# Re-planning where the vector engine runs the top-k rounds of query tile 3 among projection steps, index logits and attention heads

A Trainium2 kernel in raw Bass, reviewed for correctness before it was run.

## The reference

~~~python
import jax, jax.numpy as jnp
from jax import lax
import numpy as np
D_MODEL = 1024
BATCH = 1
SEQ = 1024
DEPTH = 2
N_HEADS_A = 8
HEAD_DIM = 64
WIDTH_A = N_HEADS_A * HEAD_DIM
N_IDX_HEADS = 8
IDX_DIM = 32
TOPK_MAX = 256
Q_BLOCK = 128
IDX_SCALE = (N_IDX_HEADS ** -0.5) * (IDX_DIM ** -0.5)
N_GROUPS_B = 8
GROUP_DIM_B = 64
WIDTH_B = N_GROUPS_B * GROUP_DIM_B
CHUNK = 128
IN_SPLITS = (WIDTH_A, HEAD_DIM, HEAD_DIM, N_IDX_HEADS * IDX_DIM, IDX_DIM, N_IDX_HEADS, WIDTH_B, WIDTH_B)
IN_WIDTH = WIDTH_A + 2 * HEAD_DIM + N_IDX_HEADS * IDX_DIM + IDX_DIM + N_IDX_HEADS + 2 * WIDTH_B
CONV_WIDTH = 31
D_FF = 4 * D_MODEL
ROPE_THETA = 10000.0
EPS = 1e-6
N_EVEN = (DEPTH + 1) // 2
N_ODD = DEPTH // 2
kernel_name = "hybrid_dsa_gmlp_conformer_block"
def rms_norm(x, g):
    xf = x.astype(jnp.float32)
    y = xf * lax.rsqrt(jnp.mean(xf * xf, axis=-1, keepdims=True) + EPS)
    return (y * g.astype(jnp.float32)).astype(x.dtype)
def rope(x, positions):
    d = x.shape[-1]
    half = d // 2
    inv_freq = ROPE_THETA ** (-jnp.arange(half, dtype=jnp.float32) * 2.0 / d)
    ang = positions.astype(jnp.float32)[..., None] * inv_freq
    cos = jnp.cos(ang)[:, :, None, :]
    sin = jnp.sin(ang)[:, :, None, :]
    xf = x.astype(jnp.float32)
    x1, x2 = xf[..., :half], xf[..., half:]
    out = jnp.concatenate([x1 * cos - x2 * sin, x2 * cos + x1 * sin], axis=-1)
    return out.astype(x.dtype)
def split_columns(z, sizes):
    outs, start = [], 0
    for s in sizes:
        outs.append(z[..., start:start + s])
        start += s
    return outs
def dsa_attention(q, k, v, qi, ki, wi):
    B, S = q.shape[0], q.shape[1]
    topk = min(TOPK_MAX, S // 4)
    nb = S // Q_BLOCK
    key_pos = jnp.arange(S)
    ki32 = ki.astype(jnp.float32)
    def to_blocks(a):
        return a.reshape((B, nb, Q_BLOCK) + a.shape[2:]).swapaxes(0, 1)
    def block_fn(args):
        blk, qb, qib, wib = args
        t = blk * Q_BLOCK + jnp.arange(Q_BLOCK)
        causal = key_pos[None, :] <= t[:, None]
        logits = jnp.einsum('bqhe,bse->bqhs', qib.astype(jnp.float32), ki32)
        score = jnp.einsum('bqh,bqhs->bqs', wib.astype(jnp.float32), jax.nn.relu(logits))
        score = jnp.where(causal[None], score, -jnp.inf)
        _, idx = lax.top_k(score, topk)
        k_sel = jax.vmap(lambda kk, ii: kk[ii])(k, idx)
        v_sel = jax.vmap(lambda vv, ii: vv[ii])(v, idx)
        valid = idx <= t[None, :, None]
        att = jnp.einsum('bqhd,bqkd->bqhk', qb.astype(jnp.float32),
                         k_sel.astype(jnp.float32)) * (HEAD_DIM ** -0.5)
        att = jnp.where(valid[:, :, None, :], att, -jnp.inf)
        p = jax.nn.softmax(att, axis=-1)
        out = jnp.einsum('bqhk,bqkd->bqhd', p, v_sel.astype(jnp.float32))
        return out.astype(qb.dtype)
    out = lax.map(block_fn, (jnp.arange(nb), to_blocks(q), to_blocks(qi), to_blocks(wi)))
    return out.swapaxes(0, 1).reshape(B, S, -1)
def spatial_gating(uv, g_v, w_s, b_s):
    B, S = uv.shape[0], uv.shape[1]
    u, vv = uv[..., :WIDTH_B], uv[..., WIDTH_B:]
    vv = rms_norm(vv, g_v)
    vv = vv.reshape(B, S // CHUNK, CHUNK, N_GROUPS_B, GROUP_DIM_B)
    w = w_s * jnp.tril(jnp.ones((CHUNK, CHUNK), dtype=w_s.dtype))[None]
    sv = jnp.einsum('gij,bcjgd->bcigd', w, vv) + b_s.T[None, None, :, :, None]
    return u * sv.reshape(B, S, WIDTH_B)
def even_layer(x, positions, g_norm, w_in, g_q, g_k, g_kidx, g_vb, w_s, b_s, w_out):
    B, S, _ = x.shape
    h = rms_norm(x, g_norm)
    z = h @ w_in
    q, k, v, qi, ki, wi, u, vb = split_columns(z, IN_SPLITS)
    q = rope(rms_norm(q.reshape(B, S, N_HEADS_A, HEAD_DIM), g_q), positions)
    k = rope(rms_norm(k, g_k)[:, :, None, :], positions)[:, :, 0]
    qi = rope(qi.reshape(B, S, N_IDX_HEADS, IDX_DIM), positions)
    ki = rope(rms_norm(ki, g_kidx)[:, :, None, :], positions)[:, :, 0]
    wi = wi * IDX_SCALE
    a_out = dsa_attention(q, k, v, qi, ki, wi)
    b_out = spatial_gating(jax.nn.gelu(jnp.concatenate([u, vb], axis=-1)), g_vb, w_s, b_s)
    return x + jnp.concatenate([a_out, b_out], axis=-1) @ w_out
def odd_layer(x, g_norm, w_pw1, w_dw, b_dw, g_conv, w_pw2):
    h = rms_norm(x, g_norm)
    z = h @ w_pw1
    y = z[..., :D_MODEL] * jax.nn.sigmoid(z[..., D_MODEL:])
    y = lax.conv_general_dilated(
        y, w_dw[:, None, :].astype(y.dtype), window_strides=(1,),
        padding=[(CONV_WIDTH - 1, 0)], dimension_numbers=('NWC', 'WIO', 'NWC'),
        feature_group_count=D_MODEL) + b_dw
    y = jax.nn.silu(rms_norm(y, g_conv))
    return x + y @ w_pw2
def channel_mixer(x, g_norm, w1, w2):
    h = rms_norm(x, g_norm)
    return x + jnp.square(jax.nn.relu(h @ w1)) @ w2
def setup_inputs(seed: int = 0) -> dict:
    key = jax.random.key(seed)
    ks = jax.random.split(key, 24)
    f32 = jnp.float32
    nrm = lambda k, shape, scale: jax.random.normal(k, shape, f32) * scale
    gain = lambda k, shape: 1.0 + 0.05 * jax.random.normal(k, shape, f32)
    x = jax.random.normal(ks[0], (BATCH, SEQ, D_MODEL), f32)
    offs = jax.random.randint(ks[1], (BATCH, 1), 0, 1024, dtype=jnp.int32)
    positions = (offs + jnp.arange(SEQ, dtype=jnp.int32)[None, :]).astype(jnp.int32)
    return {
        "x": x,
        "positions": positions,
        "ev_g_norm": gain(ks[2], (N_EVEN, D_MODEL)),
        "ev_w_in": nrm(ks[3], (N_EVEN, D_MODEL, IN_WIDTH), D_MODEL ** -0.5),
        "ev_g_q": gain(ks[4], (N_EVEN, HEAD_DIM)),
        "ev_g_k": gain(ks[5], (N_EVEN, HEAD_DIM)),
        "ev_g_kidx": gain(ks[6], (N_EVEN, IDX_DIM)),
        "ev_g_vb": gain(ks[7], (N_EVEN, WIDTH_B)),
        "ev_w_s": nrm(ks[8], (N_EVEN, N_GROUPS_B, CHUNK, CHUNK), 0.5 * CHUNK ** -0.5),
        "ev_b_s": 1.0 + nrm(ks[9], (N_EVEN, N_GROUPS_B, CHUNK), 0.05),
        "ev_w_out": nrm(ks[10], (N_EVEN, WIDTH_A + WIDTH_B, D_MODEL), (WIDTH_A + WIDTH_B) ** -0.5),
        "od_g_norm": gain(ks[11], (N_ODD, D_MODEL)),
        "od_w_pw1": nrm(ks[12], (N_ODD, D_MODEL, 2 * D_MODEL), D_MODEL ** -0.5),
        "od_w_dw": nrm(ks[13], (N_ODD, CONV_WIDTH, D_MODEL), CONV_WIDTH ** -0.5),
        "od_b_dw": nrm(ks[14], (N_ODD, D_MODEL), 0.01),
        "od_g_conv": gain(ks[15], (N_ODD, D_MODEL)),
        "od_w_pw2": nrm(ks[16], (N_ODD, D_MODEL, D_MODEL), D_MODEL ** -0.5),
        "ff_g_norm": gain(ks[17], (DEPTH, D_MODEL)),
        "ff_w1": nrm(ks[18], (DEPTH, D_MODEL, D_FF), D_MODEL ** -0.5),
        "ff_w2": nrm(ks[19], (DEPTH, D_FF, D_MODEL), 0.5 * D_FF ** -0.5),
    }
def reference(x, positions, ev_g_norm, ev_w_in, ev_g_q, ev_g_k, ev_g_kidx, ev_g_vb,
              ev_w_s, ev_b_s, ev_w_out, od_g_norm, od_w_pw1, od_w_dw, od_b_dw,
              od_g_conv, od_w_pw2, ff_g_norm, ff_w1, ff_w2):
    for layer in range(DEPTH):
        i = layer // 2
        if layer % 2 == 0:
            x = even_layer(x, positions, ev_g_norm[i], ev_w_in[i], ev_g_q[i], ev_g_k[i],
                           ev_g_kidx[i], ev_g_vb[i], ev_w_s[i], ev_b_s[i], ev_w_out[i])
        else:
            x = odd_layer(x, od_g_norm[i], od_w_pw1[i], od_w_dw[i], od_b_dw[i],
                          od_g_conv[i], od_w_pw2[i])
        x = channel_mixer(x, ff_g_norm[layer], ff_w1[layer], ff_w2[layer])
    return x
_drawn_inputs = setup_inputs
def setup_inputs(seed=0):
    import zlib
    import numpy as np
    out = dict(_drawn_inputs(seed))
    spreads = {}
    factors = {'ev_g_q': 8.0,
     'ev_g_k': 8.0,
     'ev_g_kidx': 5.064,
     'ev_g_vb': 7.143,
     'od_b_dw': 6.855,
     'ev_b_s': 4.107,
     'od_g_norm': 3.249,
     'od_g_conv': 3.043}
    for name, (base, spread) in spreads.items():
        noise = np.random.default_rng([zlib.crc32(name.encode()), seed]).standard_normal(out[name].shape)
        drawn = base * np.exp(spread * noise) if base else spread * noise
        out[name] = __import__('jax').numpy.asarray(drawn.astype(out[name].dtype))
    for name, factor in factors.items():
        out[name] = (out[name] * factor).astype(out[name].dtype)
    return out
~~~

## The kernel before

This version passed the check below.

Parts that the change does not touch are left out, as marked.

~~~python
from contextlib import ExitStack
import numpy as np
import concourse.bass as bass
from concourse import mybir
ALU = mybir.AluOpType
ACT = mybir.ActivationFunctionType
F32 = mybir.dt.float32
F32R = mybir.dt.float32r
I32 = mybir.dt.int32
AX_X = mybir.AxisListType.X
P = 128
SEQ = 1024
D = 1024
KT = D // P
HALF = 512
HT = HALF // P
HEADS, HD = 8, 64
IH, ID = 8, 32
TOPK = 256
ROUNDS = TOPK // 8
GROUPS, GD = 8, 64
IDX_SCALE = (IH ** -0.5) * (ID ** -0.5)
CONV = 31
EPS = 1e-6
K0, QI0, WI0, V0 = 0, 96, 352, 360
KH = HD // 2 + ID // 2
C0 = 424
CHUNK_COLS = [C0, 512, 512, 512]
KV, QC, UC, VC = range(4)
ORDER = ((KV, QC, UC, VC), (KV, UC, VC, QC))
NSTEP = 32
NEG = -1e30
TAKEN = -3e38
G_EV, G_FF0, G_OD, G_CONV, G_FF1, B_DW = range(6)
ZB = 16
WOUT, FF0, PW1, PW2, FF1 = ZB, ZB + 8, ZB + 72, ZB + 88, ZB + 96
EARLY = (2, 3, 6, 7)
SOLO = 2
NBLOCK = ZB + 160
STAGES = [("wout", 0, WOUT, 8), ("ff0", 0, FF0, 64), ("wout", 1, WOUT, 8), ("pw1", 0, PW1, 16),
          ("ff0", 1, FF0, 64), ("pw1", 1, PW1, 16),
          ("pw2", 0, PW2, 8), ("ff1", 0, FF1, 16 * SOLO), ("pw2", 1, PW2, 8), ("ff1", 1, FF1, 16 * SOLO)]
FIRST = {}
_n = 0
for _name, _half, _block, _count in STAGES:
    FIRST[_name, _half] = _n
    _n += _count
NUNIT = _n
AHEAD = 3
NORM_AT, Q_AT = (3, 2), 6
CAT_AT = ((2, 5), (1, 4))
LAST_CAT_AT = 7
def cats_at(half, a):
    t, h = a // 8, a % 8
    found = [(t - 1, g) for g in range(2) if h == CAT_AT[half][g] and t % 4]
    if h == LAST_CAT_AT and t % 4 == 3:
        found.append((t, 0))
    return found
IN_FLIGHT = (4, 2)
KEYS_TURN = {(5, 3): 0, (6, 1): 1, (6, 7): 2, (7, 6): 3, (19, 1): 4, (20, 1): 5, (21, 1): 6, (22, 1): 7}
QI_TURN = {(7, 2): 2, (8, 6): 3, (20, 7): 4, (24, 0): 5}
LOGIT_PLAN = {8: 4, 9: 4, 10: 4, 11: 4, **{at: 3 for at in range(21, 31)}, 31: 2}
LATE = 6
QI_LATE = {25: 6, 27: 7}
TOPK_PLAN = {11: 1, 12: 1, 13: 1, 14: 1, 15: 1, 18: 1, 24: 1, 25: 1}
TOPK_BESIDE = (12, 13, 14, 15, 20, 21, 22, 23)
LEFT_OUT = P // 8
assert sum(TOPK_PLAN.values()) + len(TOPK_BESIDE) == LEFT_OUT
TOPK_ALONE = (26, 26, 27, 27, 28, 29, 30)
TOPK_HEADS = (16, 18, 21)
STEPS_01 = 2 * (LEFT_OUT + ROUNDS)
X_SQUARES = {9: (0, 1), 10: (2, 3, 4), 11: (5, 6, 7)}
SPATIAL_AT = {(14, -1): 0, (15, -1): 1, (16, -1): 2, (19, -1): 3, (26, 0): 4, (27, 2): 5, (28, 2): 6, (29, -1): 7}
Q_FIRST = (29, -1)
SLOTS_AT = {(29, 2): 0, (29, 5): 1, (30, 0): 2, (30, 3): 3, (30, 6): 4, (31, 0): 5, (31, 3): 6, (31, 6): 7}
QI_ROTATE = {4: 2, 6: 3, 19: 4, 20: 5, 27: 6, 28: 7}
Q_ROTATE = {8: 0, 11: 1, 29: 2, 31: 3}
LOGIT_TILES = [(t, h, c0, min(c0 + HALF, P * (t + 1))) for t in range(2, 8) for h in range(IH)
               for c0 in range(0, P * (t + 1), HALF)]
def chunk_of(s):
    return ORDER[s // 16][s // 4 % 4]
def processed(s):
    return {3: 4, 4: 3}.get(s, s)
def step_of(c, t):
    return 16 * (t // 4) + 4 * ORDER[t // 4].index(c) + t % 4
def turned_at(half, a):
    if a in (32, 33, 34) and half:
        return 32 if a == 32 else None
    b = a - 2 if half else a - 1 if a <= HEADS else a - 3
    first = 32 * half if half or a <= HEADS else HEADS
    return b if first <= b < 32 * half + 32 else None
def summed_at(half, a):
    if a in (34, 35) and half:
        return 32 if a == 34 else None
    b = a - 3 if half else a - 2 if a <= HEADS + 1 else a - 4
    first = 32 * half if half or a <= HEADS + 1 else HEADS
    return b if first <= b < 32 * half + 32 else None
def slots_of(half):
    return range(32 * half, 32 * half + 36 - half)
def units_behind(s):
    return {0: (s + 4, s + 5), 1: (s + 5,), 2: (s + 5,), 3: ()}[s % 4] if 4 <= s < NSTEP - 4 else ()
def events(s):
    plan = LOGIT_PLAN.get(s, 0)
    first = sum(n for at, n in LOGIT_PLAN.items() if at < s)
    found = [(k, 0, "k", t) for (at, k), t in KEYS_TURN.items() if at == s]
    found += [(k, 1, "qi", t) for (at, k), t in QI_TURN.items() if at == s]
    found += [(KT - 1 - (plan - 1 - n) * KT // plan - 2 * (s == NSTEP - 1), 2, "logit", first + n) for n in range(plan)]
    found += [(k, 3, "first_queries", 0) for at, k in (Q_FIRST,) if at == s]
    found += [(k, 4, "slot", a) for (at, k), a in SLOTS_AT.items() if at == s]
    return sorted(found, key=lambda e: e[:2])
TOPK_BEFORE = {sum(IH * ((t + 4) // 4) for t in range(2, 6)) - back: n for back, n in {6: 2, 5: 1, 3: 1, 2: 1, 1: 1}.items()}
assert len(TOPK_ALONE) + sum(TOPK_BEFORE.values()) + len(TOPK_HEADS) == ROUNDS - LEFT_OUT
def late_logits(m):
    return range(LOGITS[LATE] + 4 * m, LOGITS[LATE] + 4 * m + 4)
def transposition_groups():
    groups = []
    for s in range(NSTEP):
        for _, _, kind, t in events(s):
            if kind in ("k", "qi"):
                groups += [(kind, t, g) for g in range(1 + (kind == "qi"))]
    for half in range(2):
        groups += [("q", 4 * half, 0), ("q", 4 * half, 1)]
        for a in slots_of(half):
            t, h = a // 8, a % 8
            if a < 32 * half + 32:
                groups += [("cat", *c) for c in cats_at(half, a)]
                if h == Q_AT and t % 4 < 3:
                    groups += [("q", t + 1, 0), ("q", t + 1, 1)]
                if a in QI_LATE:
                    groups += [("qi", QI_LATE[a], 0), ("qi", QI_LATE[a], 1)]
            b = turned_at(half, a)
            if b is not None:
                groups += [("p", b, g) for g in range((b // 8 + 4) // 4)]
        groups += [("cat", 4 * half + 3, 1)]
    return {key: n for n, key in enumerate(groups)}
TR = transposition_groups()
CATS = [n for key, n in TR.items() if key[0] == "cat"]
LOGITS = [0, 0, 0]
for _t in range(2, 8):
    LOGITS.append(LOGITS[-1] + IH * ((_t + 4) // 4))
UPS = {("ff0", 0): 0, ("ff0", 1): 32, ("ff1", 0): 64, ("ff1", 1): 64 + 8 * SOLO}
HIDDEN = 64 + 16 * SOLO
def chunks_of(stage):
    return range(SOLO if stage == "ff1" else 4)
PAIRED = range(SOLO, 4)
TERMS = 7
A11, A12, S1, S2, S3, A22, S4 = range(TERMS)
STAGE_STEPS = 4 * TERMS
PAIRED_STAGES = 2 * len(PAIRED)
PAIRED_STEPS = PAIRED_STAGES * STAGE_STEPS
READS = {A11: ((0, 0),), A12: ((0, 1),), S1: ((1, 0), (1, 1)), S2: ((0, 0),), S3: ((0, 0), (1, 0)), A22: ((1, 1),),
         S4: ((0, 1),)}
W_SUMS = (S1, S2, S3, S4)
B_SUMS = (S1, S2, S3, A22)
STARTS = (A11, A12, S1)
COPIED = (A11, S1, S2, A22)
W_AHEAD = 6
def term_of(g):
    return g // 4 % TERMS
W_LOADS = [(m, FF1 + 16 * PAIRED[2 * m // STAGE_STEPS // 2] + 8 * (2 * m // STAGE_STEPS % 2) + 2 * m % 4 + 4 * lower, late)
           for m in range(PAIRED_STEPS // 2) for lower, late in READS[term_of(2 * m)]]
W_SLOTS = 4
def loads_of(m):
    return [n for n, load in enumerate(W_LOADS) if load[0] == m]
def w_sums_through(m):
    return sum(term_of(2 * at) in W_SUMS for at in range(m + 1))
def b_sums_through(v):
    return 2 * sum(at % TERMS in B_SUMS for at in range(v + 1))
def copied(g):
    return g // STAGE_STEPS % 2 == 0 and term_of(g) in COPIED
def reads_through(g, by_copy):
    return sum(copied(at) == by_copy for at in range(g + 1))
SQUARE_AT = {(A12, 0): 4 * S1 + 3, (A12, 1): 4 * S2 + 3, (S3, 0): 4 * A22, (S3, 1): 4 * A22 + 2,
             (A22, 0): 4 * S4, (A22, 1): 4 * S4 + 2, (S4, 0): 4 * S4 + 3, (S4, 1): 4 * TERMS + 1}
SQUARES = sorted(SQUARE_AT, key=SQUARE_AT.get)
CONV_IN = {("ff0", 1): "conv0", ("ff1", 0): "conv1"}
CONSTS = 3
CONSTS_IN = 16 * 4
CREDIT = 2
CONV_BANK = 4
ON_POOL = {2: CONV}
CONV_ORDER = ([(k, ct) for group in ((0, 1, 2), (3, 4, 5), (6, 7)) for k in range(CONV) for ct in group],
              [(k, ct) for group in ((0, 1), (3, 4), (5, 6, 7)) for k in range(CONV) for ct in group
               if k >= ON_POOL.get(ct, 0)])
BANK_OF_TILE = ((0, 1, 2, 0, 1, 2, 0, 1), (0, 1, 0, 2, 0, 1, 2, 0))
CONV_UNITS = 48
POOL_TAPS = [(k, ct) for ct in ON_POOL for k in range(1, ON_POOL[ct])]
def taps_before(half):
    return half * len(CONV_ORDER[0])
def tap_before_in_bank(half, n):
    bank = BANK_OF_TILE[half][CONV_ORDER[half][n][1]]
    same = [at for at in range(n) if BANK_OF_TILE[half][CONV_ORDER[half][at][1]] == bank]
    return same[-1] if same else None
PW1_TAPS = [0] * 4 + [4] * 4 + [6] * 8
PW2_TAPS = [4] * 8
FF1_TAPS = [6] * 16
FF1_TAPS += [min(6, max(0, len(CONV_ORDER[1]) - sum(PW1_TAPS + PW2_TAPS + FF1_TAPS) - 6 * at)) for at in range(16)]
PW2_FROM = sum(PW1_TAPS)
FF1_FROM = PW2_FROM + sum(PW2_TAPS)
PW1_POOL = [0] * 8 + [1] * 8
PW2_POOL = [0, 1] * 4
FF1_POOL = [0, 1] * 4 + [2] * 6 + [1] * 2
assert sum(PW1_POOL + PW2_POOL + FF1_POOL) == len(POOL_TAPS) and sum(PW1_POOL + PW2_POOL) < CONV - 1
SQUARED = (range(8), (0, 1, 3, 4, 2, 5, 6, 7))
SQUARED_AT = ([1] * 8, [0, 0, 1, 1, 1, 1, 2, 2])
def bank_of(s):
    return s % 4 if chunk_of(s) == KV else 0 if s >= NSTEP - 4 else s % 2
def user_of_bank_before(s):
    return max((p for p in range(s) if bank_of(p) == bank_of(s)), default=None)
def wait_apart(engine, sem, value, passed):
    engine.wait_ge(sem, value)
    engine.sem_inc(passed, 1)
def branch_rows(g):
    return slice(4 - 4 * g, 8 - 4 * g)
def flat(buf, part, k):
    return buf[:, k, :] if part is None else buf[:, part, k, :]
def build(nc, x_t, positions, inv_freq, weights, gains, g_head, g_vb, w_s, b_s, w_dw, out_t):
    with ExitStack() as ctx:
        base = (nc.sbuf_base + 31) // 32 * 32
        def put(name, at, shape, dt=F32):
            size = int(np.prod(shape[1:])) * 4
            return nc.alloc_sbuf_tensor_at(name, shape, dt, offset=base + at), at + size
        KB = 1024
        h_buf, _ = put("h_buf", 0, [P, 2, KT, HALF], F32R)
        hid_buf, _ = put("hid_buf", 32 * KB, [P, 2, KT, HALF], F32R)
        first_p, _ = put("first_p", 32 * KB, [P, 2, KT, HALF])
        w_buf, _ = put("w_buf", 64 * KB, [P, 2, KT, HALF], F32R)
        raw, _ = put("raw", 96 * KB, [P, 2, KT, P])
        xt0, _ = put("xt0", 104 * KB, [P, KT, HALF])
        xt1, _ = put("xt1", 120 * KB, [P, KT, HALF])
        xt = [xt0, xt1]
        zt, a = put("zt", 104 * KB, [P, 4, V0])
        qz, a = put("qz", a, [P, HALF])
        tmp, a = put("tmp", a, [P, 2, HALF])
        pool_tmp, a = put("pool_tmp", a, [P, HALF])
        junk, a = put("junk", a, [P, HD + ID])
        inv_f, at_pos = put("inv_f", a, [P, KH])
        pos_i, _ = put("pos_i", at_pos, [P, 8], I32)
        k_stack, a = put("k_stack", a, [P, 4, HD], F32R)
        ki_stack, a = put("ki_stack", a, [P, 3, ID], F32R)
        odd_stacks = []
        for half in range(2):
            odd_k, at_ki = put(f"odd_k_stack{half}", 126 * KB + half * 8 * KB, [P, 4, HD], F32R)
            odd_ki, _ = put(f"odd_ki_stack{half}", at_ki, [P, 3, ID], F32R)
            odd_stacks.append((odd_k, odd_ki))
        bs, a = put("bs", a, [P, GROUPS])
        far, a = put("far", a, [P, P])
        pool_var, a = put("pool_var", a, [P, 16])
        assert a <= 120 * KB
        q_tok, _ = put("q_tok", 120 * KB, [P, 8, HEADS, HD])
        x_in, _ = put("x_in", 120 * KB, [P, KT, HALF])
        s_buf, a = put("s_buf", 0, [P, 2, SEQ])
        p_buf, a = put("p_buf", a, [P, 2, SEQ])
        pt_buf, a = put("pt_buf", a, [P, 2, SEQ])
        q_t0, a = put("q_t0", a, [P, HEADS, P], F32R)
        q_stack, a = put("q_stack", a, [P, HEADS, 2, HD], F32R)
        assert a <= 32 * KB
        k_t, a = put("k_t", 136 * KB, [P, SEQ], F32R)
        k_lo_t, a = put("k_lo_t", a, [P, SEQ], F32R)
        v_tok, a = put("v_tok", a, [P, 8, HD])
        score, late_stack = [None, None], []
        for t in range(2, 8):
            if t >= LATE:
                late_stack.append(put(f"late_stack{t}", a, [P, IH, 3, ID], F32R)[0])
            s, a = put(f"score{t}", a, [P, P * (t + 1)])
            score.append(s)
        late_stack.reverse()
        early, _ = put("early", a, [P, 2, KT, P])
        qi_t6, _ = put("qi_t6", a, [P, IH, P], F32R)
        qi_t7, _ = put("qi_t7", 120 * KB, [P, IH, P], F32R)
        late_tmp, _ = put("late_tmp", 124 * KB, [P, 2, HALF])
        b_tok, a = put("b_tok", a, [P, 8, HALF])
        y_buf, c = put("y_buf", 136 * KB, [P, KT, CONV - 1 + HALF])
        c_buf, c = put("c_buf", c, [P, KT, HALF])
        u_ring, c = put("u_ring", c, [P, 2, HALF])
        v_ring, c = put("v_ring", c, [P, 2, HALF])
        assert c <= a
        ident, a = put("ident", a, [P, P])
        ones, a = put("ones", a, [P, P])
        tri, a = put("tri", a, [P, P])
        gain, a = put("gain", a, [P, 6, KT])
        gh, at_half = put("gh", a, [P, HD + 2 * KH])
        minus_half, end_half = put("minus_half", at_half, [P, HEADS])
        wdw, a = put("wdw", a, [P, KT, CONV])
        assert end_half <= a
        small, a = put("small", a, [P, 176])
        at_sums = a
        sq_ring, a = put("sq_ring", a, [P, 2, HALF])
        sq_lo, _ = put("sq_lo", a, [P, HALF], F32R)
        sq_sum, a = put("sq_sum", a, [P, HALF])
        again = a
        qi_t0, a = put("qi_t0", again, [P, IH, P], F32R)
        qi_t1, _ = put("qi_t1", at_sums, [P, IH, P], F32R)
        qi_t = [None, None, qi_t0, qi_t1, qi_t0, qi_t1, qi_t6, qi_t7]
        qi_stack, a = put("qi_stack", a, [P, IH, 3, ID], F32R)
        ws, a = put("ws", a, [P, GROUPS, P])
        rope_tables, a = put("rope_tables", a, [P, 2, 8, KH])
        sin, cos = rope_tables[:, 0], rope_tables[:, 1]
        ki_t, a = put("ki_t", a, [P, SEQ], F32R)
        late_rope, _ = put("late_rope", a, [P, HALF])
        gvb, a = put("gvb", a, [P, HALF])
        end_z = a
        a_tok0, _ = put("a_tok0", again, [P, HALF])
        rms_bc, a = put("rms_bc", again, [P, HALF])
        tri_up, _ = put("tri_up", a, [P, P])
        root, _ = put("root", a, [P, HALF])
        sum_hi, a = put("sum_hi", a, [P, HALF], F32R)
        at_t_ring = a
        t_ring, a = put("t_ring", a, [P, 2, HALF])
        mask2, _ = put("mask2", a, [P, 3 * P])
        s_ring, a = put("s_ring", a, [P, 2, HALF])
# ... lines 312 to 329 left out
        x_kept = nc.dram_tensor("x_kept", (P, KT, HALF), F32)
        def yflat(k, at):
            return y_buf[:, k, bass.ds(at, HALF)]
        def scaled_tap(n):
            return (tap_early if n < sum(PW1_POOL) else u_ring)[:, n % 2]
        def gflat(g, k):
            return gain[:, g, bass.ds(k, 1)]
        psum = nc.alloc_psum_tensor("psum", [P, 8, HALF], F32)
# ... lines 338 to 353 left out
        def sem(name):
            return ctx.enter_context(nc.semaphore(name))
# ... lines 356 to 444 left out
        PREPS = ["z0", "z1", "ff0_0", "pw1_0", "ff0_1", "pw1_1", "ff1_0", "ff1_1"]
        PREP = {name: n for n, name in enumerate(PREPS)}
        STATS = ["z0", "z1", "ff0_0", "pw1_0", "ff0_1", "conv0", "pw1_1", "ff1_0", "conv1", "ff1_1"]
        STAT = {name: n for n, name in enumerate(STATS)}
        MEANS = [s for s in STATS if s[0] != "z"]
        MEAN = {name: n for n, name in enumerate(MEANS)}
        OPERAND = {("ff0", 0): (h_buf, hid_buf), ("pw1", 0): (h_buf, None), ("ff0", 1): (hid_buf, h_buf),
# ... lines 452 to 924 left out
        def _(pool):
# ... lines 926 to 949 left out
            T = nc.gpsimd.tensor_tensor
# ... lines 951 to 962 left out
            def index_queries(s, t):
# ... lines 964 to 967 left out
                qi_stack = stack_of_queries(t)
                q = zt[:, t % 4, QI0:WI0].rearrange("p (n d) -> p n d", n=IH)
                rope(q, t, IH, ID)
                nc.gpsimd.tensor_copy(qi_stack[:, :, 2, :], q)
                link(nc.gpsimd.tensor_copy(qi_stack[:, :, 0, :], q))
# ... lines 973 to 1042 left out
            def units(first, count, job=None, last=False, taps=None, taps_from=0):
                def group(i):
                    for r in range(4):
# ... lines 1046 to 1049 left out
                        if taps:
                            add_taps(taps_from + sum(taps[:4 * i + r]), taps[4 * i + r])
                if taps:
                    for i in range(count // 4):
# ... lines 1054 to 1059 left out
            def mlp(stage, half, hidden):
                first, ups = FIRST[stage, half], UPS[stage, half]
                for q in chunks_of(stage):
# ... lines 1063 to 1068 left out
                    if q == 0 and (stage, half) == ("ff1", 0):
                        done = sum(PW1_POOL + PW2_POOL)
                        units(first, 8, hidden_lo, taps=FF1_POOL[:8], taps_from=done)
                        units(first + 8, 8, taps=FF1_POOL[8:], taps_from=done + sum(FF1_POOL[:8]))
                        continue
                    units(first + 16 * q, 8, hidden_lo)
# ... lines 1075 to 1086 left out
            for name, half, _, count in STAGES:
# ... lines 1088 to 1118 left out
                else:
                    units(first, 8, taps=PW2_POOL if (name, half) == ("pw2", 0) else None, taps_from=sum(PW1_POOL))
        @block.scalar
        def _(act):
# ... lines 1123 to 1324 left out
            def scale_taps(first, count):
                for n in range(first, first + count):
# ... lines 1327 to 1331 left out
                    if n >= 2:
                        act.wait_ge(conv_pool, n - 1)
                    if n == sum(PW1_POOL):
                        act.wait_ge(act_silu, CREDIT + KT)
                    nc.scalar.activation(scaled_tap(n), yflat(ct, k), ACT.Copy, scale=wdw[:, ct, k:k + 1]
                                         ).then_inc(conv_scaled, 1)
            def units(first, count, job=None, last=False, unrolled=False, taps=None, taps_from=0):
                def group(i):
                    for r in range(4):
# ... lines 1341 to 1345 left out
                        if taps:
                            scale_taps(taps_from + sum(taps[:4 * i + r]), taps[4 * i + r])
                if first == 0 or taps or unrolled:
                    for i in range(count // 4):
# ... lines 1350 to 1386 left out
            def conv_squares(half):
# ... lines 1388 to 1392 left out
                def late_job(i, r):
                    done = sum(SQUARED_AT[1][:4 * i + r])
                    for n in range(done, done + SQUARED_AT[1][4 * i + r]):
                        ct = SQUARED[1][n]
# ... lines 1397 to 1403 left out
            def mlp(stage, half, hidden, following):
                first, ups = FIRST[stage, half], UPS[stage, half]
                for q in chunks_of(stage):
# ... lines 1407 to 1418 left out
                    if q == 0 and (stage, half) == ("ff1", 0):
                        done = sum(PW1_POOL + PW2_POOL)
                        units(first, 8, hidden_hi, taps=FF1_POOL[:8], taps_from=done)
                        units(first + 8, 8, taps=FF1_POOL[8:], taps_from=done + sum(FF1_POOL[:8]))
                        continue
                    if q == 3 and (stage, half) == ("ff0", 1):
# ... lines 1425 to 1439 left out
            for name, half, _, count in STAGES:
# ... lines 1441 to 1459 left out
                elif name == "pw2":
                    prepare = final(first, half, f"ff1_{half}", G_FF1, OPERAND[name, half][1])
                    units(first, 8, both(prepare, keep_second if half else None), taps=None if half else PW2_POOL,
                          taps_from=sum(PW1_POOL))
                elif name == "pw1":
                    def gate(part):
# ... lines 1466 to 1519 left out
            def square_hidden(n, term, z):
# ... lines 1521 to 1525 left out
                else:
                    act.wait_ge(product_read, reads_through(g + 1, False))
                    relus = sum(t != A22 for t, _ in SQUARES[:SQUARES.index((term, z)) + 1])
                    nc.scalar.activation(x, x, ACT.Relu).then_inc(pair_relu, 1)
                    act.wait_ge(pair_relu, 6 * (n // 2) + relus)
# ... lines 1531 to 1536 left out
            for g in range(PAIRED_STEPS):
# ... lines 1538 to 1544 left out
                for n in range(0, PAIRED_STAGES, 2):
                    for (term, z), at in SQUARE_AT.items():
                        if n * STAGE_STEPS + at == g:
                            square_hidden(n, term, z)
        @block.vector
        def _(dve):
            V = nc.vector
# ... lines 1552 to 1627 left out
            TWO_PI = 2 * np.pi
# ... lines 1629 to 1631 left out
            MAGIC = 1.5 * 2 ** 23
# ... lines 1633 to 1648 left out
            def process_keys(s, t, n):
                dve.wait_ge(z_read, s + 1)
                z = zt[:, t % 4]
                V.tensor_scalar(w_idx[t % 4], z[:, WI0:WI0 + IH], -IDX_SCALE if t == 2 else IDX_SCALE, None, ALU.mult)
                x, g = (a.rearrange("p (a d) -> p a d", a=2) for a in (z[:, K0:QI0], gh[:, HD:HD + 2 * KH]))
                dve.wait_ge(r_up, n + 1)
# ... lines 1655 to 1695 left out
            def index_scores(n):
# ... lines 1697 to 1699 left out
                sums = psum[:, 6:8, :].rearrange("p b n -> p (b n)") if t >= LATE else scores
                dst, src, w = (scores if h == IH - 1 else sums)[:, c0:c1], relu_of(n)[:, 0:c1 - c0], w_idx[t % 4][:, h:h + 1]
                if h == 0:
                    ins = V.tensor_scalar(dst, src, w, None, ALU.mult)
# ... lines 1704 to 1765 left out
            def attention_slot(a, half=0):
# ... lines 1767 to 1785 left out
                if h == Q_AT - 3 and t % 4 < 3:
                    split_queries(t + 1)
                if a in TOPK_HEADS:
                    topk((3,), next_alone())
                if h == 7 and t % 4 < 3:
# ... lines 1791 to 1793 left out
            for s in range(NSTEP):
# ... lines 1795 to 1802 left out
                for _, _, kind, n in events(s):
                    if kind == "logit":
                        for _ in range(TOPK_BEFORE.get(n, 0)):
                            topk((3,), next_alone())
                    if kind in ("logit", "slot"):
# ... lines 1808 to 1811 left out
                if s in TOPK_BESIDE:
                    beside = topk_in_parts((2, 3), 4 * rounds)
                    rounds += 1
                alone = TOPK_ALONE.count(s)
                if alone and c == VC:
                    beside = topk_in_parts((3,), next_alone())
# ... lines 1818 to 1899 left out
            def conv_squares(half):
                def job(i, r):
                    done = sum(SQUARED_AT[half][:4 * i + r])
                    for at in range(done, done + SQUARED_AT[half][4 * i + r]):
                        n = 8 * half + at
# ... lines 1905 to 1955 left out
            def mlp(stage, half, following):
# ... lines 1957 to 1968 left out
                for q in chunks_of(stage):
# ... lines 1970 to 1983 left out
                    if late and q == 0:
                        for r in range(16):
                            if r < 8:
                                relu_scaled(r // 4, r % 4)
                            else:
                                add_residual(down, half)((r - 8) // 4, r % 4)
                            done = FF1_FROM + sum(FF1_TAPS[:r])
                            convolve(1, done, done + FF1_TAPS[r])
                        continue
# ... lines 1993 to 2005 left out
                    if late:
                        squares = conv_squares(1)
                        for r in range(8):
                            relu_scaled(r // 4, r % 4)
                            done = FF1_FROM + sum(FF1_TAPS[:16 + r])
                            convolve(1, done, done + FF1_TAPS[16 + r])
                            squares(r // 4, r % 4)
# ... lines 2013 to 2051 left out
            for name, half, _, count in STAGES:
# ... lines 2053 to 2075 left out
                elif name == "pw2":
# ... lines 2077 to 2082 left out
                    for m in range(8):
                        done = PW2_FROM + sum(PW2_TAPS[:m])
                        residual(m // 4, m % 4)
                        convolve(1, done, done + PW2_TAPS[m] // 2)
                        prepare(m // 4, m % 4)
                        convolve(1, done + PW2_TAPS[m] // 2, done + PW2_TAPS[m])
                elif name == "pw1":
# ... lines 2090 to 2098 left out
                    if half:
                        dve.wait_ge(hid_lo, CREDIT + 64)
                        swish, scale = swish_arg(0), (scale_pair(0), scale_pair(1))
                        for m in range(16):
# ... lines 2103 to 2105 left out
                            if m == 8:
                                first_tap(2)
                            done = sum(PW1_TAPS[:m])
                            convolve(1, done, done + PW1_TAPS[m])
                    else:
# ... lines 2111 to 2165 left out
def kernel(**inputs):
# ... lines 2167 to 2173 left out
    q, kvi, u, v = (w_in[:, 0:512], w_in[:, 512:936], w_in[:, 936:1448], w_in[:, 1448:1960])
    k, v_a, qi, ki, wi = np.split(kvi, np.cumsum([HD, HD, IH * ID, ID]), axis=1)
    kvi = np.concatenate([k[:, :HD // 2], ki[:, :ID // 2], k[:, HD // 2:], ki[:, ID // 2:], qi, wi, v_a,
                          np.zeros((D, 512 - C0), w_in.dtype)], axis=1)
# ... lines 2178 to 2204 left out
    }
    arrays = {name: np.ascontiguousarray(a) for name, a in arrays.items()}
    nc = bacc.Bacc("TRN2", target_bir_lowering=False, num_devices=1,
                   dynamic_dma_scratch_size=1024)
    args = [nc.dram_tensor(name, a.shape, mybir.dt.from_np(a.dtype), kind="ExternalInput").ap()
            for name, a in arrays.items()]
    out_t = nc.dram_tensor("out_t", (KT, P, SEQ), F32, kind="ExternalOutput").ap()
    build(nc, *args, out_t)
# ... lines 2213 to 2215 left out
~~~

## The change

The change takes the three top-k rounds that ran among the attention heads and moves them into the projection phase. Two go beside the V-chunk work of steps 24 and 25, and one goes in front of index logit 44. The number of selection rounds is unchanged, and the vector engine should have less to do while the heads run.

~~~diff
--- before.py
+++ after.py
@@ -65,10 +65,10 @@
 TOPK_PLAN = {11: 1, 12: 1, 13: 1, 14: 1, 15: 1, 18: 1, 24: 1, 25: 1}
 TOPK_BESIDE = (12, 13, 14, 15, 20, 21, 22, 23)
 LEFT_OUT = P // 8
 assert sum(TOPK_PLAN.values()) + len(TOPK_BESIDE) == LEFT_OUT
-TOPK_ALONE = (26, 26, 27, 27, 28, 29, 30)
-TOPK_HEADS = (16, 18, 21)
+TOPK_ALONE = (24, 25, 26, 26, 27, 27, 28, 29, 30)
+TOPK_HEADS = ()
 STEPS_01 = 2 * (LEFT_OUT + ROUNDS)
 X_SQUARES = {9: (0, 1), 10: (2, 3, 4), 11: (5, 6, 7)}
 SPATIAL_AT = {(14, -1): 0, (15, -1): 1, (16, -1): 2, (19, -1): 3, (26, 0): 4, (27, 2): 5, (28, 2): 6, (29, -1): 7}
 Q_FIRST = (29, -1)
@@ -107,9 +107,9 @@
     found += [(KT - 1 - (plan - 1 - n) * KT // plan - 2 * (s == NSTEP - 1), 2, "logit", first + n) for n in range(plan)]
     found += [(k, 3, "first_queries", 0) for at, k in (Q_FIRST,) if at == s]
     found += [(k, 4, "slot", a) for (at, k), a in SLOTS_AT.items() if at == s]
     return sorted(found, key=lambda e: e[:2])
-TOPK_BEFORE = {sum(IH * ((t + 4) // 4) for t in range(2, 6)) - back: n for back, n in {6: 2, 5: 1, 3: 1, 2: 1, 1: 1}.items()}
+TOPK_BEFORE = {sum(IH * ((t + 4) // 4) for t in range(2, 6)) - back: n for back, n in {6: 2, 5: 1, 4: 1, 3: 1, 2: 1, 1: 1}.items()}
 assert len(TOPK_ALONE) + sum(TOPK_BEFORE.values()) + len(TOPK_HEADS) == ROUNDS - LEFT_OUT
 def late_logits(m):
     return range(LOGITS[LATE] + 4 * m, LOGITS[LATE] + 4 * m + 4)
 def transposition_groups():
~~~

## The check

The check is the build for the chip, then a run in the instruction-level simulator with its race detector on. The run must end, and the outputs must be finite and agree with the reference within bounds. The ways it can end:

A. it passes
B. a data race: two accesses to the same memory (SBUF, PSUM or DRAM) that nothing orders, a PSUM bank conflict among them
C. a semaphore race: a wait that different increments can meet, or an increment or clear that is not ordered with a wait and can change what the wait sees
D. deadlock or hang: instructions wait on each other for ever, whether the build finds the cycle, the simulator stops, or the run times out
E. NaN or inf turns up in an output or on the way
F. wrong values: finite, but they differ from the reference by more than the check allows
G. a read of memory that was never written or still holds another tile's data, or an access out of bounds
H. the build refuses the kernel: no space, an operand or instruction that the hardware rules do not allow, or a check of the builder such as low-precision accumulation
I. the chip stops the program with an error

## The review, before the run

**What changes.** Only three tables of constants change. No buffer, address, instruction shape or dtype does. The risk is therefore the order of the top-k rounds on the vector engine and the semaphore values tied to that order.

**Round totals.** `ROUNDS - LEFT_OUT` is 32 - 16 = 16. Before, 7 alone + 6 before logits + 3 in heads made 16. Now 9 + 7 + 0 makes 16. The assert holds, tile 3 still gets 32 rounds and tile 2 still gets 16. Values should not change if every round runs in order.

**Logit key.** The sum over t = 2..5 is 8·(1+1+2+2) = 48, so `4: 1` adds key 44. By `LOGIT_PLAN`, steps 8–11 carry logits 0–15, step 29 carries 40–42, step 30 carries 43–45 and step 31 carries 46–47. Logit 44 exists and falls in step 30, after every shared round. This is safe.

**Chunk test.** For s = 24 and 25, `ORDER[1][2]` is VC, so `if alone and c == VC` takes the same path as steps 26 and 27. With a count of 1, the in-parts round is the only one intended there. Using `beside` in VC is already exercised.

**Removing the head rounds.** Slots 16, 18 and 21 simply lose a `topk`. Tile 3's attention starts at slot 24, so finishing earlier cannot make its mask late. The scores of tile 3 exist from step 11 on, so no unwritten read appears.

**Order of shared and alone rounds: the least trusted place.** Shared rounds are `topk_in_parts((2, 3), 4 * rounds)`, two tiles with two instructions each. `STEPS_01 = 2 * (LEFT_OUT + ROUNDS)` = 96 = 16·4 + 16·2. This fits one running count of steps: 64 for the shared rounds, then 32 for the alone ones. The second argument looks like the number of steps already finished, which the vector engine waits for on its own semaphore.

Counting shared rounds under the new plan:
- `TOPK_PLAN` at 11, 12, 13, 14, 15 and 18 gives 6.
- `TOPK_BESIDE` at 12–15 and 20–23 gives 8.
- After step 23 that is 14 rounds, or 56 steps.
- The last two shared rounds are still `24: 1, 25: 1` in `TOPK_PLAN`.

In the old plan the first alone round was at step 26, after round 16 and step count 64. Now an alone round is issued at step 24. Even if step 24's shared round goes first, only 15 rounds, or 60 steps, are done. If `next_alone()` starts at `4 * LEFT_OUT` = 64, the vector engine waits for 64 with the count at 60 or 56. The increments to 64 come from step 25, which is later in the same in-order instruction stream. Nothing else can supply them, so the engine blocks itself and the others then starve behind it.

If `next_alone()` is instead computed from the current `rounds`, the fault takes another form. The alone round at step 24 raises the count by 2. The shared round of step 25 then still asks for `4 * rounds` = 60 while the true count is 62. That wait by itself would pass before the alone replace is known to be complete. Its replace would also not wait for its own maxima. The Trainium skill's VectorE page says program order on that engine does not make a read after a write safe, so this would be a race.

A pass needs bookkeeping that allows interleaving, such as a count that includes alone rounds in both calls. The visible `4 * rounds` in the shared call argues against it. The definitions of `next_alone` and `topk` are left out, so the choice between hang and race is an inference.

**Other points.** PSUM banks, DMA, matmul groups and transposition numbers do not depend on these tables. The Pool and Scalar instruction streams do not either, as far as shown. Selection arithmetic is unchanged, and no new NaN source or space demand appears.

Chances: A 20%, B 17%, C 2%, D 56%, E 0.5%, F 3%, G 0.5%, H 0.5%, I 0.5%.

Forecast: D

## The result

The version deadlocked.

~~~text
DeadlockException: Deadlock detected!
simulate(): machine quiescent with 6 timeline(s) still parked — deadlock:
  core 0 I-12395: parked on SemWait { wait: SyncWait { sync_type: semaphore, id: 135, ant_name: Some("z_read"), wait_mode: sem_ge_imm, wait_value: Some(26), wait_reg: None }, receive_overhead_ns: 8 }
  core 0 I-14848: parked on SemWait { wait: SyncWait { sync_type: semaphore, id: 144, ant_name: Some("logit_used"), wait_mode: sem_ge_imm, wait_value: Some(29), wait_reg: None }, receive_overhead_ns: 8 }
  core 0 I-14851: parked on DeviceAcquire { device: Engine { engine: Activation, component: WAIT_STAGE }, role: OTHER, parts: DeviceParts { mask: 65535, mode: 0 } }
  core 0 I-1771: parked on SemWait { wait: SyncWait { sync_type: semaphore, id: 136, ant_name: Some("z_proc"), wait_mode: sem_ge_imm, wait_value: Some(25), wait_reg: None }, receive_overhead_ns: 12 }
  core 0 I-19373: parked on SemWait { wait: SyncWait { sync_type: semaphore, id: 163, ant_name: Some("topk_step"), wait_mode: sem_ge_imm, wait_value: Some(64), wait_reg: None }, receive_overhead_ns: 11 }
  core 0 I-24426: parked on SemWait { wait: SyncWait { sync_type: semaphore, id: 125, ant_name: Some("lo_up"), wait_mode: sem_ge_reg, wait_value: None, wait_reg: Some("SP_tmp_312") }, receive_overhead_ns: 0 }
  Core 0: DVE waits for an instruction of its own.
  The program has branches, so an instruction said to be still to come may never run.
  Core 0: DVE is stuck at I-19373 (EventSemaphore, just before kernel.py:1718): topk_step (Sem163) is 56 and must be >= 64. DVE I-19374 (Max, kernel.py:1718) would add 1, but comes 1 instruction after this wait, on the same engine; 183 more instructions would add to it.
  Core 0: SP is stuck at I-24426 (FusedRegOps, just before kernel.py:531): lo_up (Sem125) is 31 and must be >= 32. PL I-12400 (TensorTensor, kernel.py:941) would add 1, but comes 3 instructions after I-12395, where PL is stuck; 148 more instructions would add to it.
  Core 0: PL is stuck at I-12395 (EventSemaphore, just before kernel.py:997): z_read (Sem135) is 25 and must be >= 26. ACT I-14854 (Activation, kernel.py:1194) would add 1, but comes 3 instructions after I-14848, where ACT is stuck; 6 more instructions would add to it.
  Core 0: PE is stuck at I-1771 (EventSemaphore, just before kernel.py:713): z_proc (Sem136) is 24 and must be >= 25. DVE I-19379 (TensorScalarPtr, kernel.py:1689) would add 1, but comes 4 instructions after I-19373, where DVE is stuck; 7 more instructions would add to it.
[cut]
~~~

## The repair

A later version passed the same check. Against the failing version:

~~~diff
--- before.py
+++ after.py
@@ -60,19 +60,19 @@
 KEYS_TURN = {(5, 3): 0, (6, 1): 1, (6, 7): 2, (7, 6): 3, (19, 1): 4, (20, 1): 5, (21, 1): 6, (22, 1): 7}
 QI_TURN = {(7, 2): 2, (8, 6): 3, (20, 7): 4, (24, 0): 5}
 LOGIT_PLAN = {8: 4, 9: 4, 10: 4, 11: 4, **{at: 3 for at in range(21, 31)}, 31: 2}
 LATE = 6
 QI_LATE = {25: 6, 27: 7}
 TOPK_PLAN = {11: 1, 12: 1, 13: 1, 14: 1, 15: 1, 18: 1, 24: 1, 25: 1}
 TOPK_BESIDE = (12, 13, 14, 15, 20, 21, 22, 23)
 LEFT_OUT = P // 8
 assert sum(TOPK_PLAN.values()) + len(TOPK_BESIDE) == LEFT_OUT
-TOPK_ALONE = (24, 25, 26, 26, 27, 27, 28, 29, 30)
+TOPK_ALONE = (26, 26, 26, 27, 27, 27, 28, 29, 30)
 TOPK_HEADS = ()
 STEPS_01 = 2 * (LEFT_OUT + ROUNDS)
 X_SQUARES = {9: (0, 1), 10: (2, 3, 4), 11: (5, 6, 7)}
 SPATIAL_AT = {(14, -1): 0, (15, -1): 1, (16, -1): 2, (19, -1): 3, (26, 0): 4, (27, 2): 5, (28, 2): 6, (29, -1): 7}
 Q_FIRST = (29, -1)
 SLOTS_AT = {(29, 2): 0, (29, 5): 1, (30, 0): 2, (30, 3): 3, (30, 6): 4, (31, 0): 5, (31, 3): 6, (31, 6): 7}
 QI_ROTATE = {4: 2, 6: 3, 19: 4, 20: 5, 27: 6, 28: 7}
 Q_ROTATE = {8: 0, 11: 1, 29: 2, 31: 3}
 LOGIT_TILES = [(t, h, c0, min(c0 + HALF, P * (t + 1))) for t in range(2, 8) for h in range(IH)
~~~

## Why

**Cause.** The line is `TOPK_ALONE = (24, 25, 26, 26, 27, 27, 28, 29, 30)`. It places rounds that work on tile 3 alone in steps 24 and 25. Two rounds shared by tiles 2 and 3 are still planned for those steps, by `24: 1, 25: 1` in `TOPK_PLAN`.

**Arithmetic.** A `TOPK_BESIDE` round is `topk_in_parts((2, 3), 4 * rounds)`; the call for the `TOPK_PLAN` rounds is left out. By `4 * rounds` and `STEPS_01`, each shared round adds four to `topk_step`. There are 16 of them (`LEFT_OUT = P // 8`).
- `TOPK_PLAN` at 11, 12, 13, 14, 15 and 18 gives 6 by the end of step 23.
- `TOPK_BESIDE` at 12–15 and 20–23 gives 8.
- That is 14 rounds, or 56 increments. The tool reports `topk_step (Sem163) is 56`.

The awaited value is 64 = 4 · 16, the count after the last shared round. The definition of `next_alone()` is left out, but the reported 64 fits an alone round that first waits for all shared rounds.

**Order.** Steps 24 to 27 are VC steps of the second half, so in step 24 the code reaches `beside = topk_in_parts((3,), next_alone())`. That puts the wait I-19373 in the vector engine's stream. The missing eight increments belong to the shared rounds of steps 24 and 25. The count of 56 shows that neither had run, so both lie later in the same stream. The tool says the same: "DVE waits for an instruction of its own". The nearest instruction that would add, the Max I-19374, is also one behind the wait.

**The other engines follow.**
- PE waits at I-1771 for `z_proc` to reach 25. It is 24, and the instruction that adds is DVE I-19379, four after the stuck wait.
- PL waits at I-12395 for `z_read` 26, which ACT I-14854 would supply. ACT is stuck before that at I-14848, on `logit_used` 29. The entry naming who would raise `logit_used` was cut off. The vector engine's `index_scores` is the likely source.
- SP waits for `lo_up` 32, which PL I-12400 would add, behind PL's own wait.

**Repair.** `TOPK_ALONE = (26, 26, 26, 27, 27, 27, 28, 29, 30)` moves the two early rounds to steps 26 and 27. By then the shared rounds of steps 24 and 25 have run, `topk_step` can reach 64, and the first alone wait can be met. There are still nine entries, so the assert 9 + 7 + 0 = 16 holds as before.

This is a cure. The repair edits no wait, and the work is placed after what it waits for. Lowering this wait alone (not run) would leave the later shared rounds waiting for `4 * rounds`, which as far as the printed code shows does not count the alone rounds on tile 3.

The repair changes nothing else. `TOPK_HEADS = ()` and the new logit entry `4: 1` stay in the passing version, so neither is at fault.

**Not settled.** The bodies of `topk`, `topk_in_parts` and `next_alone` are left out. How 64 is computed is therefore inferred from the value and the counts. That step 24's shared round comes after its alone round is likewise shown by the count, not by a printed line.

## On a chip

It would hang on a chip as well. The vector engine would wait for increments that its own later instructions make, and the Trainium skill's "Debugging Trainium Hangs" names an unsatisfiable set of semaphore waits as a cause of kernel hangs. No chip run is shown.

## The review in hindsight

The review was right in cause and letter. The deciding step was to count shared rounds under the new plan: "After step 23 that is 14 rounds, or 56 steps." It set that against a first alone wait of `4 * LEFT_OUT` = 64. Both numbers appear in the tool's message, and "the engine blocks itself and the others then starve behind it" matches the report.

It left open whether the count would be 60 or 56, and whether the outcome would be a hang or a race. That was fair, because the bodies of `next_alone` and `topk` and the call for the `TOPK_PLAN` rounds are left out. There is no real flaw in the reasoning. It also rightly cleared the new logit key 44 and the emptied `TOPK_HEADS`, both of which remain in the passing version.

## What to carry to other kernels

When a schedule table moves work earlier, list everything whose semaphore count that work waits for, and check that whatever of it runs on the same engine still comes before the work in that engine's stream. An assert on the total number of rounds says nothing about their order. Add up the semaphore at the new place and compare it with the awaited value: here 56 against 64.
